# Two-layer transformer trunk: attention, convolution and scan mixers, dense and expert feed-forward

A Trainium2 kernel in Tile, and a series of changes to it. Each change is traced through the code, then its result is given.

Each layer runs `mixer`, which projects the input into attention, convolution and S5 branches, and then a feed-forward block: `dense` in the first layer, `moe` in the second. Weights stream from DRAM through a ring of [P, 2048] tiles. Many weight matmuls use high and low F32R parts, which the Scalar engine and the Vector or GpSimd engine prepare, and accumulate in PSUM banks drawn from tags such as `tr`, `acc` and `y`. In `rest`, the string `SEQ[l]` interleaves the steps of the branch generators. Tile orders reads against writes and hands out slots; `issue_after` only pins some instruction orders.

## The inputs

The reference program's inputs, by name, type and shape:

~~~text
x: float32 [1, 256, 1024]
p: float32 [2, 1, 256, 256]
positions: int32 [1, 256]
w_in: float32 [2, 1024, 2072]
w_out: float32 [2, 1024, 1024]
cmp_pe: float32 [2, 2, 32, 64]
cmp_w1: float32 [2, 2, 2048, 256]
cmp_b1: float32 [2, 2, 256]
cmp_w2: float32 [2, 2, 256, 64]
cmp_b2: float32 [2, 2, 64]
conv_w: float32 [2, 31, 256]
conv_b: float32 [2, 256]
conv_ln_g: float32 [2, 256]
conv_ln_b: float32 [2, 256]
s5_a_re: float32 [2, 16, 64]
s5_a_im: float32 [2, 16, 64]
s5_log_dt: float32 [2, 16]
s5_b_re: float32 [2, 16, 64, 16]
s5_b_im: float32 [2, 16, 64, 16]
s5_c_re: float32 [2, 16, 16, 64]
s5_c_im: float32 [2, 16, 16, 64]
s5_d: float32 [2, 256]
s5_glu_w: float32 [2, 256, 256]
s5_glu_b: float32 [2, 256]
ffn_w1: float32 [1, 1024, 2816]
ffn_w3: float32 [1, 1024, 2816]
ffn_w2: float32 [1, 2816, 1024]
moe_router: float32 [1, 1024, 8]
moe_w1: float32 [1, 8, 1024, 3584]
moe_w3: float32 [1, 8, 1024, 3584]
moe_w2: float32 [1, 8, 3584, 1024]
ple_gate_w: float32 [2, 1024, 1024]
ple_gate_b: float32 [2, 1024]
ple_proj: float32 [2, 256, 1024]
ln_g: float32 [2, 3, 1024]
ln_b: float32 [2, 3, 1024]
~~~

## The kernel

This version passes the check below. Parts that the changes do not touch are left out, as marked.

~~~python
import math
from contextlib import ExitStack, contextmanager
import concourse.bass as bass
import concourse.tile as tile
from concourse import mybir
F32 = mybir.dt.float32
F32R = mybir.dt.float32r
I32 = mybir.dt.int32
U32 = mybir.dt.uint32
AF = mybir.ActivationFunctionType
ALU = mybir.AluOpType
AX = mybir.AxisListType
P = 128
D = 1024
S = 256
TT = S // P
KT = D // P
DEPTH = 2
IN_W = 2072
D_FF = 2816
D_FFE = 3584
NE = 8
ALPHA = (2 * DEPTH) ** 0.25
LN_EPS = 1e-5
NEG = -1e30
NB = 15
_C = {}
# ... lines 28 to 32 left out
C_TOT = _cw
_L = {}
# ... lines 35 to 40 left out
L_TOT = _lw + (_lw % 2)
# ... lines 42 to 118 left out
PI_MAX = 3.1415925
LATER = ("oh", "ol", "kr", "cy", "uz", "u5")
TORD = (1, 0)
ORDER = (4, 5, 0, 1, 2, 3, 6, 7)
SEQ = ("ascawcswwwwacwcwasasssaavsaswwwaaa", "accawwswcscawwsawsasasvsawaaswawaw")
POOLW = (0, 2, 4, 6)
POOLN = ((6, 7, 8, 9), (4, 9, 10, 11))
POOLA = ((4,), (0, 1, 2, 3, 4))
RB = 4
EARLY = 8
RBN = 2
OV = 2
HB = 4
GRP = 2
SM = 64
OVF = 6
BK = 33
KCV = (1, 2)
GH = 3
RH = 7
PJ = 8
KL = 4
GK = (9, 2)
GT = ("tr", "tr", "one", "one")
GT0 = ("o", "y", "bu", "s")
CHUNKS = ((0, 1024), (1024, 1024), (2048, 1024), (3072, 512))
TP, CG, NG, NI = 4, 32, 8, 8
UW = S + TP * (NI - 1)
HALVES = [slice(0, 512), slice(512, 1024)]
THIRDS = [slice(0, 512), slice(512, 768), slice(768, 1024)]
RG = (0, 0)
RW = (0, 0)
PG = (HALVES, THIRDS)
PW = (HALVES, THIRDS)
class Trunk:
    def __init__(self, ctx, tc, a, out):
        self.tc, self.nc, self.a, self.out = tc, tc.nc, a, out
        pool = lambda name, bufs, **k: ctx.enter_context(tc.tile_pool(name=name, bufs=bufs, **k))
# ... lines 157 to 165 left out
    @contextmanager
    def after(self, *insts):
        with ExitStack() as st:
            for i in insts:
                st.enter_context(self.tc.issue_after(i.ins))
            yield
    @contextmanager
    def psum(self, name, **tags):
        with self.tc.tile_pool(name=name, bufs=1, space=bass.MemoryType.PSUM) as ps:
# ... lines 175 to 178 left out
    def bank(self, tag, name, banks=1):
        ps, tags = self.ps
        if tag == "one":
            turn = [t for t, n in tags.items() if t != "tr" for _ in range(n)]
            tag = turn[self.turn % len(turn)]
            self.turn += 1
        return ps.tile([P, 512 * banks], F32, tag=tag, name=name, bufs=tags[tag])
    def acc(self, name="acc"):
        return self.bank("acc", name, 2).rearrange("p (a b) -> p a b", a=2)
    def tr(self, name="tr"):
        return self.bank("tr", name)
    def pair(self, name, tag="one"):
        return [self.bank(tag, name) for _ in range(2)]
    def C(self, n, w, off=0):
        return self.c[:, _C[n] + off : _C[n] + off + w]
    def load(self, src, a, b):
        v = self.room(F32, "wraw")[:, : a * b].rearrange("p (a b) -> p a b", a=a)
        self.loaded = self.nc.sync.dma_start(v, src)
        return v
    def room(self, dt, name):
        pool, tag, n = self.ring[self.nload % len(self.ring)]
        self.nload += 1
        return pool.tile([P, 2048], dt, tag=tag, name=name, bufs=n)
    def turned(self, *less):
        n = self.nload % len(self.ring)
        return [r for r in self.ring[n:] + self.ring[:n] if r[:2] not in less]
    def parts(self, raw, a, b, low=None):
        nc = self.nc
        step = max(1, 1024 // b)
        for i0 in range(0, a, step):
            m = min(step, a - i0)
            n = m * b
            flat = raw[:, i0 : i0 + m].rearrange("p a b -> p (a b)")
            both = self.st.tile([P, 2, 1024], F32R, tag="hl", name="whl", bufs=HB)
            hi, lo = both[:, 0, :n], both[:, 1, :n]
            self.split(hi, lo, flat, low)
            h3, l3 = (t.rearrange("p (a b) -> p a b", a=m) for t in (hi, lo))
            for i in range(m):
                yield i0 + i, h3[:, i], l3[:, i]
    def stream(self, src, a, b):
        yield from self.parts(self.pre.pop(0) if self.pre else self.load(src, a, b), a, b)
    def lazy(self, src, a, b, k0):
        box = []
        def raw():
            if not box:
                box.append(self.load(src, a, b))
            return box[0]
# ... lines 226 to 234 left out
        return [piece(i0) for i0 in range(0, a, step)]
    def mm3(self, dst, xh, xl, wh, wl, start, stop):
        mm = self.nc.tensor.matmul
        mm(dst, xh, wh, start=start, stop=False)
        mm(dst, xl, wh, start=False, stop=False)
        return mm(dst, xh, wl, start=False, stop=stop)
    def split(self, dh, dl, src, low=None):
        h = self.hi = self.nc.scalar.activation(dh, src, AF.Copy)
        return h, (low or self.nc.vector).tensor_tensor(dl, src, dh.bitcast(F32), op=ALU.subtract)
    def split_scaled(self, hi, lo, t, f):
        self.nc.scalar.activation(hi, t, AF.Copy, scale=f)
        self.nc.vector.scalar_tensor_tensor(lo, t, f, hi.bitcast(F32), op0=ALU.mult, op1=ALU.subtract)
        return [(hi[:, i], lo[:, i]) for i in range(2)]
    def new_xT(self, dt=F32R):
        self.xh, self.xl = (self.cp.tile([P, KT, S], dt, tag=n, name=n) for n in ("xh", "xl"))
    def make_xT(self, src, tt, h):
        nc = self.nc
        ts = slice(tt * P, (tt + 1) * P)
        k4 = slice(4 * h, 4 * h + 4)
        ps = self.tr("xtr")
        for i in range(4):
            k = 4 * h + i
            self.xtr = nc.tensor.transpose(ps[:, i * P : (i + 1) * P], src[:, k * P : (k + 1) * P], self.ident)
        self.xlast = self.split(self.xh[:, k4, ts], self.xl[:, k4, ts], ps.rearrange("p (k t) -> p k t", k=4))
    def gelu(self, t, u):
        nc = self.nc
        nc.scalar.activation(t, u, AF.Square, scale=math.sqrt(0.044715))
        nc.vector.scalar_tensor_tensor(t, t, 1.0, u, op0=ALU.add, op1=ALU.mult)
        nc.scalar.activation(t, t, AF.Tanh, scale=math.sqrt(2.0 / math.pi))
    def range_reduce(self, ang, sc, ni, nf):
        nc = self.nc
# ... lines 266 to 274 left out
    def setup(self):
# ... lines 276 to 278 left out
        xT = self.st.tile([P, 2048], F32, tag="raw", name="wraw", bufs=RB).rearrange("p (k t) -> p k t", k=KT)
# ... lines 280 to 284 left out
        self.c = self.s5p.tile([P, C_TOT], F32, name="c")
        nc.sync.dma_start(self.c, a["consts"])
        sq = self.lp.tile([P, 2, D], F32, tag="lnp", name="sq", bufs=1).rearrange("p a d -> p (a d)")[:, : 5 * P]
        nc.sync.dma_start(sq, a["squares"])
        self.pos = cp.tile([P, TT], I32, name="pos")
# ... lines 290 to 293 left out
        self.eps = cp.tile([P, 1], F32, name="eps")
        nc.vector.memset(self.eps, LN_EPS)
        sqr = cp.tile([P, 5, P], F32R, name="sqr")
# ... lines 297 to 299 left out
        self.kTz = cp.tile([P, 2, 2, S], F32, tag="kTz", name="kTz")
        self.kbz = self.s5p.tile([P, 2, 16], F32, name="kbz")
        self.rcos = self.s5p.tile([P, TT, 64], F32, name="rcos")
        self.rsin = self.s5p.tile([P, TT, 64], F32, name="rsin")
    def load_x(self):
        self.x = self.xp.tile([P, TT, D], F32, tag="x", name="x")
        self.nc.sync.dma_start(self.x, self.a["x"][0].rearrange("(t p) d -> p t d", p=P))
    def layer_params(self, l, queue):
        pk = self.s5p.tile([P, L_TOT], F32, tag="pk", name="pk")
# ... lines 309 to 311 left out
    def layer_tables(self, scr, rope):
# ... lines 313 to 320 left out
        mag = self.s5p.tile([P, 8], F32, tag="mag", name="mag")
# ... lines 322 to 372 left out
        E = self.ep.tile([P, 2, 8, 256], F32, tag="E", name="E")
        tmp = spare.rearrange("p (j u b) -> p j u b", j=2, u=16)
        CT = self.s5p.tile([P, 3, 8, 32], F32, tag="CT", name="CT")
# ... lines 376 to 404 left out
    def ln_params(self, l, i, pool=None, tag="lnp", queue=None):
        t = (pool or self.lp).tile([P, 2, D], F32, tag=tag, name="lnp", bufs=1)
        (queue or self.nc.gpsimd).dma_start(t.rearrange("p a d -> p (a d)"), self.a["lnp"][l, i : i + 1, :].to_broadcast([P, 2 * D]))
        return t
    def layer_norm(self, r, fill, lnp, out, done, pieces=HALVES):
        nc, sm = self.nc, self.sm
        cols = HALVES
        st = sm.tile([P, 3, 6], F32, tag="bst", name="bst")[:, : len(pieces)]
# ... lines 413 to 417 left out
        mv = sm.tile([P, 2], F32, tag="mv", name="mv")
        nc.vector.bn_aggr(mv, st)
        rs = sm.tile([P, 1], F32, tag="rs", name="rs")
# ... lines 421 to 430 left out
    def residual(self, acc, x):
        return lambda c: self.nc.vector.scalar_tensor_tensor(x[:, c], x[:, c], ALPHA, at(acc, c), op0=ALU.mult, op1=ALU.add)
    def square_parts(self, order, raw, low):
        nc = self.nc
        out = {}
        for n, k in enumerate(order):
            if n % 2 == 0:
                both = self.st.tile([P, 2, D], F32R, tag="hl", name="whi", bufs=HB)
            hi = both[:, n % 2]
            src, lo = raw(k), low(k)
            nc.scalar.activation(hi, src, AF.Copy)
            for c in range(0, D, 512):
                (nc.gpsimd if n in POOLW else nc.vector).tensor_tensor(lo[:, c : c + 512], src[:, c : c + 512], hi[:, c : c + 512].bitcast(F32), op=ALU.subtract)
            out[k] = (hi, lo)
            yield out
    def square(self, acc, lh, ll, parts, order, bias=None, pieces=HALVES, rows=KT // 2):
        first = order[:rows]
        seq = [(k, c) for k in first for c in pieces] + [(k, c) for c in pieces for k in order[rows:]]
        for k, c in seq:
            wh, wl = parts[k]
            if bias is not None and k == order[0]:
                self.nc.tensor.matmul(at(acc, c), self.onesr[0:BK], bias[0:BK, c], start=True, stop=False)
            end = self.mm3(at(acc, c), lh(k), ll(k), wh[:, c], wl[:, c], k == order[0] and bias is None, k == order[-1])
        return end
    def mixer(self, l, mp):
        nc, a, sm = self.nc, self.a, self.sm
        xh, xl = self.xh, self.xl
        w = a["w_in"][l].rearrange("(k p) c -> p k c", p=P)
        tk = lambda tt: slice(tt * P, (tt + 1) * P)
        mm = nc.tensor.matmul
        flat = mp.tile([P, 2, 16, 2, 16], F32, tag="flat", name="flat")
        upad = mp.tile([P, 2, UW + TP], F32, tag="upad", name="upad")
# ... lines 463 to 468 left out
        def kv_columns():
            kv = [self.acc(f"kv{tt}") for tt in range(TT)]
            def mms(tt, k, wh, wl):
                for h, (c0, c1) in enumerate(((0, 512), (512, 792))):
                    m = self.mm3(kv[tt][:, h, : c1 - c0], xh[:, k, tk(tt)], xl[:, k, tk(tt)], wh[:, c0:c1], wl[:, c0:c1], k == 0, k == 7)
                return m
            held = []
            for ku in range(4):
                if ku == 2:
                    yield kv
                for kk, wh, wl in self.stream(w[:, 2 * ku : 2 * ku + 2, 512:1304], 2, 792):
                    k = 2 * ku + kk
                    late = bool(self.late)
                    m = mms(0, k, wh, wl)
                    if late:
                        held.append((k, wh, wl))
                        if k < HB - 1:
                            continue
                        self.make_late(m)
                        for h in held:
                            mms(1, *h)
                    else:
                        mms(1, k, wh, wl)
                    if cv is not None:
                        advance(cv, KCV[l])
            yield kv
        cv = None
        kvs = kv_columns()
        if l:
            next(kvs)
        za = [self.tr(f"z{i}") for i in range(3)]
        for ku in range(4):
            for kk, wh, wl in self.stream(w[:, 2 * ku : 2 * ku + 2, 1304:2072], 2, 768):
# ... lines 502 to 509 left out
        sg = mp.tile([P, 2, S], F32, tag="csg", name="csg")
        nc.scalar.activation(sg, z2[1], AF.Tanh, scale=0.5)
        nc.vector.scalar_tensor_tensor(upad[:, :, 30 : 30 + S], sg, 1.0, z2[0], op0=ALU.add, op1=ALU.mult)
        u5 = mp.tile([P, 2, S], F32, tag="u5", name="u5")
        nc.vector.tensor_copy(u5, z2[2])
        if l == 0:
            scr = self.xp.tile([P, 2048], F32, tag="pp", name="scr")
# ... lines 517 to 520 left out
        cy = mp.tile([P, 2, S], F32, tag="cy", name="cy")
# ... lines 522 to 525 left out
        kr = mp.tile([P, TT, 3, P], F32, tag="kr", name="kr")
        vv = mp.tile([P, TT, 3, P], F32, tag="vv", name="vv")
        gt = mp.tile([P, TT, 24], F32, tag="gt", name="gt")
        def rope(dst, src, tt, nb, nh):
            n = nb * nh
            m1 = mp.tile([P, 8, 64], F32, tag="s5t1", name="rm1", bufs=2)
            m2 = mp.tile([P, 8, 64], F32, tag="s5t2", name="rm2", bufs=2)
            M1 = m1[:, :n].rearrange("p (b h) d -> p b h d", b=nb)
            M2 = m2[:, :n].rearrange("p (b h) d -> p b h d", b=nb)
            cb = self.rcos[:, tt].unsqueeze(1).unsqueeze(1)
            sb = self.rsin[:, tt].unsqueeze(1).unsqueeze(1)
            nc.vector.tensor_mul(M1, src, cb.to_broadcast([P, nb, nh, 64]))
            nc.vector.tensor_mul(M2[:, :, :, 32:64], src[:, :, :, 0:32], sb[:, :, :, 0:32].to_broadcast([P, nb, nh, 32]))
            nc.vector.tensor_mul(M2[:, :, :, 0:32], src[:, :, :, 32:64], sb[:, :, :, 32:64].to_broadcast([P, nb, nh, 32]))
            return nc.vector.tensor_add(dst, M1, M2)
# ... lines 541 to 549 left out
        for ku in range(2):
            for kk, wh, wl in self.stream(w[:, 4 * ku : 4 * ku + 4, 0:512], 4, 512):
                k = 4 * ku + kk
                for tt in range(TT):
                    qlast = self.mm3(qa[tt], xh[:, k, tk(tt)], xl[:, k, tk(tt)], wh, wl, k == 0, k == 7)
            if ku == 0:
                advance(cmp, 1)
        advance(cv)
        advance(cmp, 1)
        qT = mp.tile([P, 4, S], F32, tag="qT", name="qT")
        for tt in range(TT):
            qr = mp.tile([P, 4, 2, 64], F32, tag="pT", name="qr", bufs=2)
            rlast = rope(qr.rearrange("p g v d -> p v g d"), qa[tt].rearrange("p (v g d) -> p v g d", v=2, g=4), tt, 2, 4)
            ps = self.tr("qTp")
            for g in range(4):
                nc.tensor.transpose(ps[:, g * P : (g + 1) * P], qr[:, g].rearrange("p v d -> p (v d)"), self.ident)
            qcopy = nc.scalar.activation(qT[:, :, tk(tt)], ps.rearrange("p (g t) -> p g t", g=4), AF.Copy, scale=0.125)
        ps = self.tr("kTp")
        for b in range(2):
            for tt in range(TT):
                nc.tensor.transpose(ps[:, (b * 2 + tt) * P : (b * 2 + tt + 1) * P], kr[:, tt, 1 + b], self.ident)
        p3 = ps.rearrange("p (b t) -> p b t", b=2)
        nc.scalar.activation(self.kTz[0:64, :, 0], p3[0:64], AF.Copy)
        nc.scalar.activation(self.kTz[64:128, :, 1], p3[64:128], AF.Copy)
        self.order = [qlast.ins, rlast.ins, qcopy]
        def rest():
            if l == 0:
                with self.after(self.loaded):
                    self.load_x()
                    lnp = self.ln_params(l, 0, queue=nc.sync)
            wo = a["w_out"][l].rearrange("(k p) f -> p k f", p=P)
            raws, lows = {}, {}
            def raw(k):
                u = k // 2
                if u not in raws:
                    raws[u] = self.load(wo[:, 2 * u : 2 * u + 2], 2, D)
                return raws[u][:, k % 2]
            for k in ORDER[:6:2]:
                raw(k)
            for k in ORDER[::2]:
                pool, tag, n = (self.st, "raw", RB) if len(lows) < 3 else (self.xp, "pp", 1)
                lows[k // 2] = pool.tile([P, 2, D], F32R, tag=tag, name="wlo2", bufs=n)
            raw(ORDER[6])
            gens = {"c": cmp, "s": s5, "v": self.conv(l, mp, cy, mix), "a": self.attention(l, mp, qT, cmp, vv, gt, mix)}
            sp = self.square_parts(ORDER, raw, lambda k: lows[k // 2][:, k % 2])
            parts = None
            for g in SEQ[l]:
                if g == "v":
                    advance(gens[g])
                elif g == "w":
                    parts = next(sp, parts)
                else:
                    advance(gens[g], 1)
            for g in "csva":
                advance(gens[g])
            self.new_xT()
            for parts in sp:
                pass
            pj = self.ple_proj(l, mp) if l + 1 < DEPTH else iter(())
            advance(pj, 1)
            if l:
                lnp = self.ln_params(l, 0)
            x = self.x
            for n, tt in enumerate(TORD):
                acc = [self.bank(t, f"wo{n}") for t in (("y", "bu"), ("s", "s", "o")[: len(PW[l])])[n]]
                with self.tc.issue_after(end.ins) if n else ExitStack():
                    pieces = PW[l] if n else HALVES
                    end = self.square(acc, lambda k: mix[k][0][:, tk(tt)], lambda k: mix[k][1][:, tk(tt)], parts, ORDER, None, pieces, RW[l] if n else KT // 2)
                if n:
                    with self.after(end):
                        advance(pj, PJ)
                todo = (lambda *a: self.late.append(a)) if n and l % 2 == 0 else self.make_xT
                norm = lambda: self.layer_norm(x[:, tt], self.residual(acc, x[:, tt]), lnp, x[:, tt], lambda h, c: todo(x[:, tt], tt, h), pieces)
                if n and l % 2:
                    self.last = end, norm
                else:
                    norm()
            advance(pj)
        return rest
    def compress(self, l, mp, flat, kr, vv, gt, qt):
# ... lines 630 to 635 left out
        for j, src in enumerate((kr, vv)):
# ... lines 637 to 643 left out
            cT = mp.tile([P, 2, S], F32, tag="pT", name="cT", bufs=2)
# ... lines 645 to 649 left out
            for hf in range(2):
                nc.vector.tensor_tensor(
                    flat[:, j, hf * 8 : hf * 8 + 8, :, 0:NB],
                    blk[:, :, :, hf : hf + NB, 0].rearrange("p v i n -> p i v n"),
                    col("pe", 8, j * 16 + hf * 8).unsqueeze(2).unsqueeze(3).to_broadcast([P, 8, 2, NB]),
                    op=ALU.add,
                )
        yield
        ps = self.tr("cmph")
        ws = []
        for j in range(2):
            w1 = a["cmp_w1"][l, j].rearrange("(i p) f -> p i f", p=P)
            ws.append([self.load(w1[:, u * 8 : u * 8 + 8], 8, 256) for u in range(2)])
        for i in range(0, 16, 2):
            for j in range(2):
# ... lines 665 to 668 left out
        hid = mp.tile([P, 256], F32, tag="chid", name="chid")
# ... lines 670 to 673 left out
        hk = mp.tile([P, 2, 32], F32, tag="hk", name="hk")
        hv = mp.tile([P, 2, 4, 32], F32, tag="hv", name="hv")
        ut = mp.tile([P, 2, 2, 2, 32], F32, tag="chid", name="cu")
# ... lines 677 to 696 left out
        vr = mp.tile([P, 64], F32, tag="vr", name="vr")
        nc.vector.scalar_tensor_tensor(vr, ps[:, 64:128], 0.5, col("b2v", 64), op0=ALU.mult, op1=ALU.add)
        VB = mp.tile([P, 8, 64], F32, tag="VB", name="VB")
# ... lines 700 to 710 left out
        pc = mp.tile([P, TT, 8, 16], F32, tag="pc", name="pc")
# ... lines 712 to 714 left out
        mx = sm.tile([P, TT, 8], F32, tag="cmx", name="cmx")
# ... lines 716 to 720 left out
        su = sm.tile([P, TT, 8], F32, tag="csu", name="csu")
# ... lines 722 to 730 left out
        pcT = mp.tile([P, S], F32, tag="pcT", name="pcT")
        nc.scalar.activation(pcT, ps[:, :S], AF.Copy)
        self.pcT = pcT
    def attention(self, l, mp, qT, cmp, vv, gt, mix):
# ... lines 735 to 741 left out
        for tt in TORD:
# ... lines 743 to 747 left out
            for b in range(2):
                for g0 in range(0, 4, ng):
# ... lines 750 to 754 left out
                    mx = sm.tile([P, 4], F32, tag="mx", name="mx", bufs=3)[:, :nh]
                    nc.vector.tensor_reduce(mx, s3, axis=AX.X, op=ALU.max, negate=True)
                    p = mp.tile([P, 1024 if item % 3 == 2 else 512], F32, tag="flat" if item % 3 == 2 else "p", name="p", bufs=1 if item % 3 == 2 else 2)[:, :512].rearrange("p (h k) -> p h k", h=nh)
                    su = sm.tile([P, 4], F32, tag="su", name="su", bufs=3)[:, :nh]
# ... lines 759 to 772 left out
                    pT = mp.tile([P, 512], F32, tag="pT", name="pT", bufs=2)
# ... lines 774 to 780 left out
            if oh is None:
                oh, ol = (mp.tile([P, 4, S], F32R, tag=t, name=t) for t in ("oh", "ol"))
                mix[0:4] = [(oh[:, g], ol[:, g]) for g in range(4)]
            self.split(oh[:, :, tk(tt)], ol[:, :, tk(tt)], o.rearrange("p (g t) -> p g t", g=4))
    def conv_taps(self, l, mp, upad, y):
# ... lines 786 to 788 left out
        u = [mp.tile([P, half, UW], F32, tag=t, name="cu4") for t in ("oh", "ol")]
# ... lines 790 to 805 left out
    def conv(self, l, mp, y, mix):
# ... lines 807 to 815 left out
        sq = mp.tile([P, 2, S], F32, tag="csg", name="csq")
# ... lines 817 to 820 left out
        rs = mp.tile([P, 2, UW + TP], F32, tag="upad", name="crs")[:, 0, :S]
# ... lines 822 to 826 left out
        o = mp.tile([P, 2, S], F32, tag="csg", name="co")
        nc.scalar.activation(o, y, AF.Tanh, scale=0.5)
        nc.vector.scalar_tensor_tensor(o, o, 1.0, y, op0=ALU.add, op1=ALU.mult)
        mix[4:6] = self.split_scaled(*(mp.tile([P, 2, S], F32R, tag=t, name=n) for t, n in (("kr", "ch"), ("cy", "cl"))), o, 0.5)
    def s5_layer(self, l, mp, u5, mix):
        nc = self.nc
        col = self.col
        mag, CT, E = self.s5t
        mm = nc.tensor.matmul
        BT = col("BT", 512).rearrange("p (t k s) -> p t k s", t=2, k=2)
        glu = col("glu", 512).rearrange("p (k c) -> p k c", k=2)
        y = self.bank("y", "ya").rearrange("p (c t) -> p c t", c=2)
        self.new_xT(F32)
        for ct in range(2):
            hs = []
            for q in range(4):
                j = 4 * ct + q
                r = slice(q * 32, q * 32 + 32)
                ps = self.bank("bu", "bu").rearrange("p (k t) -> p k t", k=2)
                with self.tc.issue_after(self.order[0]):
                    for k in range(2):
                        mm(ps[:, k], BT[r, ct, k], u5[r, ct], start=True, stop=True)
                eb = lambda k: E[:, k, j].unsqueeze(1).to_broadcast([P, 2, S])
                t1 = mp.tile([P, 2, S], F32, tag="s5t1", name="s5t1", bufs=2)
                t2 = mp.tile([P, 2, S], F32, tag="s5t2", name="s5t2", bufs=2)
                with self.tc.issue_after(self.order[1]):
                    nc.vector.tensor_mul(t1, ps, eb(0))
                    nc.vector.tensor_mul(t2, ps, eb(1))
                nc.vector.tensor_add(t1[:, 0], t1[:, 0], t2[:, 1])
                nc.vector.tensor_sub(t1[:, 1], t1[:, 1], t2[:, 0])
                mb = mag[:, j : j + 1].to_broadcast([P, S])
                h = mp.tile([P, 2, S], F32, tag="s5h", name="s5h", bufs=2)
                for k in range(2):
                    nc.vector.tensor_tensor_scan(h[:, k], mb, t1[:, k], 0.0, op0=ALU.mult, op1=ALU.add)
                ea, es = (t[:, 2 * q : 2 * q + 2] for t in (self.xh, self.xl))
                (nc.gpsimd if j in POOLA[l] else nc.vector).tensor_tensor(ea, h, eb(0), op=ALU.mult)
                nc.gpsimd.tensor_tensor(es, h, eb(1), op=ALU.mult)
                hs.append(((0, ea[:, 0]), (1, es[:, 1]), (2, ea[:, 1]), (2, es[:, 0])))
                if q < 3:
                    yield
            for n in range(4):
                for q in range(4):
                    var, src = hs[q][n]
                    mm(y[q * 32 : q * 32 + 32, ct], CT[:, var, 4 * ct + q], src, start=(n == 0), stop=(n == 3))
            yield
        z = u5
        for ct in range(2):
            nc.vector.scalar_tensor_tensor(z[:, ct], u5[:, ct], col("s5_d", 1, ct), y[:, ct], op0=ALU.mult, op1=ALU.add)
        t = mp.tile([P, 2, S], F32, tag="s5t2", name="s5g", bufs=2)
        self.gelu(t, z)
        nc.vector.scalar_tensor_tensor(z, t, 1.0, z, op0=ALU.add, op1=ALU.mult)
        ps = self.bank("bu", "glu").rearrange("p (c t) -> p c t", c=2)
        sg = mp.tile([P, 2, S], F32, tag="s5t1", name="s5sg", bufs=2)
# ... lines 880 to 884 left out
        sp = mp.tile([P, 4, S], F32R, tag="uz", name="sp")
        mix[6:8] = self.split_scaled(sp[:, 0:2], sp[:, 2:4], z, 0.25)
    def ple_proj(self, l, mp):
        nc, a = self.nc, self.a
        n = 2 * S
        def split(raw, hi, lo):
            nc.scalar.activation(hi, raw, AF.Copy)
            nc.gpsimd.tensor_tensor(lo, raw, hi.bitcast(F32), op=ALU.subtract)
            return hi, lo
        raw = mp.tile([P, 2, UW + TP], F32, tag="upad", name="pin").rearrange("p a b -> p (a b)")[:, :n]
        nc.sync.dma_start(raw.rearrange("p (k t) -> p k t", k=2), a["pT"][l].rearrange("(k p) t -> p k t", p=P))
        pin = mp.tile([P, 2, n], F32R, tag="qT", name="ps")
        ph, pl = (t.rearrange("p (k t) -> p k t", k=2) for t in split(raw, pin[:, 0], pin[:, 1]))
        w = {}
        for tag, k, h in (("s5h", 0, 0), ("flat", 0, 1), ("pT", 1, 0), ("p", 1, 1)):
            raw = mp.tile([P, n], F32, tag=f"s5t{k + 1}", name="pwr", bufs=2)
            nc.sync.dma_start(raw, a["ple_proj"][l, k * P : (k + 1) * P, h * n : (h + 1) * n])
            if tag == "flat":
                both = mp.tile([P, 2, n], F32R, tag=tag, name="pw")
                to = both[:, 0], both[:, 1]
            else:
                to = [mp.tile([P, n], F32R, tag=tag, name="pw", bufs=2) for _ in range(2)]
            w[k, h] = split(raw, *to)
        yield
        self.pp = self.xp.tile([P, TT, D], F32, tag="pp", name="pp")
# ... lines 910 to 920 left out
    def ple_late(self, l):
        a = self.a
        n = 2 * S
        self.ring, self.nload = self.turned((self.xp, "pp")), 0
        self.pp = self.xp.tile([P, TT, D], F32, tag="pp", name="pp")
        pT = list(self.parts(self.load(a["pT"][l].rearrange("(k p) t -> p k t", p=P), 2, S), 2, S, self.nc.gpsimd))
        w = list(self.parts(self.load(a["ple_proj"][l].rearrange("(k p) f -> p k f", p=P), 2, D), 2, D, self.nc.gpsimd))
        yield
        for tt in range(TT):
            ts = slice(tt * P, (tt + 1) * P)
            for h in range(2):
                hs = slice(h * 512, (h + 1) * 512)
                ps = self.bank("one", "pp")
                for (k, ph, pl), (_, wh, wl) in zip(pT, w):
                    self.mm3(ps, ph[:, ts], pl[:, ts], wh[:, hs], wl[:, hs], k == 0, k == 1)
                self.nc.scalar.activation(self.pp[:, tt, hs], ps, AF.Copy, scale=0.5)
                yield
    def ple_load(self, l):
        w = self.a["ple_gate_w"][l].rearrange("(k p) f -> p k f", p=P)
        return (self.load(w[:, 2 * u : 2 * u + 2], 2, D) for u in range(4))
    def ple_bias(self, l, raw, out):
        nc = self.nc
        src = self.a["ple_gate_b"][l : l + 1, :]
        nc.gpsimd.memset(raw[0:BK], 0.0)
        for r in (0, BK - 1):
            nc.gpsimd.dma_start(raw[r : r + 1], src)
        nc.gpsimd.tensor_copy(out[0:BK], raw[0:BK])
        lo = slice(BK - 1, BK)
        nc.gpsimd.tensor_tensor(out[lo], raw[lo], out[lo].bitcast(F32), op=ALU.subtract)
        return out
    def ple_gate(self, l, raws, low, normed, bias, lnp):
        nc = self.nc
        x = self.x
        sp = self.square_parts(range(KT), lambda k: raws[k // 2][:, k % 2], low)
        for k in range(KT):
            with self.after(*normed) if k >= GK[l] else ExitStack():
                parts = next(sp)
        for tt in range(TT):
            ts = slice(tt * P, (tt + 1) * P)
            pieces = PG[l] if tt else HALVES
            acc = [self.bank("one", "pg") for _ in pieces]
            with self.tc.issue_after(end.ins) if tt else ExitStack():
                end = self.square(acc, lambda k: self.xh[:, k, ts], lambda k: self.xl[:, k, ts], parts, range(KT), bias, pieces, RG[l] if tt else KT // 2)
            e = self.pp[:, tt]
            def fill(c):
                g = at(acc, c)
                nc.scalar.activation(g, g, AF.Tanh, scale=0.5)
                nc.vector.scalar_tensor_tensor(e[:, c], g, 1.0, e[:, c], op0=ALU.add, op1=ALU.mult)
                nc.vector.scalar_tensor_tensor(e[:, c], x[:, tt, c], ALPHA, e[:, c], op0=ALU.mult, op1=ALU.add)
            def done(h, c):
                if l == DEPTH - 1:
                    nc.sync.dma_start(self.out[0, ts, c], x[:, tt, c])
                elif tt:
                    self.late.append((x[:, tt], tt, h))
                else:
                    self.make_xT(x[:, tt], tt, h)
            self.layer_norm(e, fill, lnp, x[:, tt], done, pieces)
    def dense(self, l, fp):
# ... lines 979 to 981 left out
        NK = D_FF // P
        hh = fp.tile([P, NK, S], F32R, tag="hh", name="hh")
        hl = fp.tile([P, NK, S], F32R, tag="hl", name="hl")
        ts = lambda tt: slice(tt * P, (tt + 1) * P)
        c0 = 0
        while c0 < D_FF:
# ... lines 988 to 1003 left out
            h = fp.tile([P, TT, 512], F32, tag="h", name="h", bufs=2)
# ... lines 1005 to 1016 left out
            if c0 == 1024 and l + 1 < DEPTH:
                self.layer_params(l + 1, nc.gpsimd)
                with self.tc.issue_after(si.ins), self.tc.issue_after(mu.ins):
                    advance(self.layer_tables(fp.tile([P, 2 * D], F32, tag="scr", name="scr"), False))
# ... lines 1021 to 1032 left out
        bias = self.ple_bias(l, fp.tile([P, TT, 512], F32, tag="h", name="gb", bufs=2).rearrange("p a b -> p (a b)"), fp.tile([P, D], F32R, tag="gbr", name="gbr"))
        normed = [self.layer_norm(x[:, tt], self.residual(acc[tt], x[:, tt]), lnp, x[:, tt], lambda h, c: self.make_xT(x[:, tt], tt, h)) for tt in range(TT)]
        low = [fp.tile([P, 4, D], F32R, tag=t, name="glo") for t in ("hh", "hl")]
        self.ple_gate(l, raws, lambda k: low[k // 4][:, k % 4], normed[0], bias, self.ln_params(l, 2))
    def moe(self, l, mp):
# ... lines 1038 to 1043 left out
        comb = mp.tile([P, TT, NE], F32, name="comb")
        self.ring.append((mp, "raw", 1))
        self.pre = [self.load(*s) for s in self.expert_loads(j, 0)[:EARLY]]
        th = mp.tile([P, TT, D], F32R, tag="th", name="th")
        tl = mp.tile([P, TT, D], F32R, tag="tl", name="tl")
        y = self.x
        slots = self.slot
        Da = self.cp.tile([P, 2, TT, 2, P], F32R, tag="kTz", name="Dm")
        def one_hot(e, tt):
# ... lines 1053 to 1055 left out
            return Dm[:, tt].rearrange("p i s -> p (i s)")
        def split(tt):
            nc.scalar.activation(th[:, tt], self.x[:, tt], AF.Copy)
            return nc.gpsimd.tensor_tensor(tl[:, tt], self.x[:, tt], th[:, tt].bitcast(F32), op=ALU.subtract)
        def weights():
            wt = mp.tile([P, TT, 2], F32, name="rwt")
            den = mp.tile([P, TT], F32, name="rden")
# ... lines 1063 to 1073 left out
        A, B = TORD
# ... lines 1075 to 1104 left out
        cnt = mp.tile([P, NE], F32, name="cnt")
        nc.vector.tensor_copy(cnt, ps[:, 0:NE])
        cint = mp.tile([1, 1 + NE], I32, name="cint")
        nc.vector.tensor_copy(cint[:, 1:], cnt[0:1])
        advance(got)
        cmax = mp.tile([P, 1], F32, name="cmax")
# ... lines 1111 to 1113 left out
        rank2 = mp.tile([P, TT, NE], F32, name="rank2")
# ... lines 1115 to 1119 left out
        def norm(tt):
            normed.append(self.layer_norm(y[:, tt], None, lnp, y[:, tt], lambda h, c: self.make_xT(y[:, tt], tt, h)))
            return normed[-1]
        normed = []
        def pair(e):
            advance(self.gather(th, tl, [one_hot(e, tt) for tt in range(TT)], S, GT))
        for e in range(NE):
            if e == OVF:
# ... lines 1128 to 1131 left out
                self.pre = [self.load(*s) for s in self.expert_loads(j, e)[: len(main)]]
                self.ring, self.nload = [ov] * ov[2], 0
                pre, self.pre = self.pre, []
                self.overflow(j, mp, Da[:, e // 2 % 2], cint, th, tl, rank, sel, comb, y)
                self.ring, self.pre, self.nload = main + self.ring, pre, len(main)
                pair(e)
            Dm = Da[:, e // 2 % 2]
            es = ts(e % 2)
            De = [Dm[:, tt, e % 2] for tt in range(TT)]
            D2 = mp.tile([P, TT, P], F32, tag="D2", name="D2")
            for tt in range(TT):
                nc.vector.tensor_scalar(D2[:, tt], slots, rank2[:, tt, e : e + 1], sel[:, tt, e : e + 1], op0=ALU.is_equal, op1=ALU.mult)
            ce = [comb[:, tt, e : e + 1] for tt in range(TT)]
            n = nc.tensor.value_load(cint[0:1, e + 1 : e + 2], min_val=0, max_val=S)
            ahead = (lambda: pair(e + 1)) if e % 2 and e + 1 not in (OVF, NE) else None
            last = e == NE - 1
            self.expert(mp, self.expert_loads(j, e), n, self.xh[:, :, es], De, [D2[:, tt] for tt in range(TT)], ce, y, ahead, norm if last else None)
            if e == NE - 2:
                lnp = self.ln_params(l, 1, mp, "tl")
                more = mp.tile([P, 2, D], F32R, tag="th", name="more")
                bias = self.ple_bias(l, mp.tile([P, D], F32, tag="h2", name="gb"), more[:, 0])
        advance(self.ple_late(l))
        raws = list(self.ple_load(l))
        low = [t[:, i] for t in [self.room(F32R, "glo").rearrange("p (a d) -> p a d", a=2) for _ in range(4)] for i in range(2)]
        lnp = self.ln_params(l, 2, mp, "tl")
        self.ple_gate(l, raws, lambda k: low[k], normed[0], bias, lnp)
    def expert_loads(self, j, e):
        w = [self.a[nm][j, e].rearrange("(k p) f -> p k f", p=P) if isinstance(e, int) else self.a[nm][j, bass.ds(e, 1)].rearrange("o (k p) f -> p (o k) f", p=P) for nm in ("moe_w1", "moe_w3", "moe_w2")]
        out = []
        for c0, cw in CHUNKS:
            ku = 2048 // cw
            out += [(v[:, u * ku : (u + 1) * ku, c0 : c0 + cw], ku, cw) for v in w[:2] for u in range(KT // ku)]
        return out + [(w[2][:, 2 * u : 2 * u + 2], 2, D) for u in range(D_FFE // P // 2)]
    def gather(self, th, tl, Dm, n, tags):
        nc = self.nc
        banks = [self.bank(t, "xe") for t in tags]
        for tt in TORD:
            if tt == TORD[1]:
                self.xh = xe = self.cp.tile([P, KT, S], F32, tag="xh", name="xe")
            for k in range(KT):
                ps, at = banks[k // 2], k % 2 * n
                for src in (th, tl):
                    first, last = (k % 2, tt, src) == (0, TORD[0], th), (k % 2, tt, src) == (1, TORD[1], tl)
                    self.gmm = nc.tensor.matmul(ps[:, at : at + n], src[:, tt, k * P : (k + 1) * P], Dm[tt], start=first, stop=last)
                if k % 2 and tt == TORD[1]:
                    v = ps[:, : 2 * n].rearrange("p (k s) -> p k s", k=2)
                    if k % 4 == 1:
                        nc.scalar.activation(xe[:, k - 1 : k + 1, :n], v, AF.Copy)
                    else:
                        nc.vector.tensor_copy(xe[:, k - 1 : k + 1, :n], v)
                if tt == TORD[0] and k in (GH, KT - 1):
                    yield
    def flush(self):
        while self.todo:
            self.todo.pop(0)()
# ... lines 1187 to 1195 left out
    def expert(self, mp, loads, n, xe, Dm, D2, comb, y, ahead=None, done=None):
# ... lines 1197 to 1200 left out
        rows = (slice(0, SM), slice(P - SM, P))
        def pair(name):
            acc = self.pair(name)
            if n is not None:
                for h in range(2):
                    nc.vector.memset(acc[h][rows[1 - h]], 0.0)
            return acc
        hts = []
        def turn(ci, hw, hbs):
            nb = hw // P
            ht = mp.tile([P, 2 * nb, P], F32, tag=f"h{ci}", name="ht", bufs=1)
# ... lines 1212 to 1221 left out
        DT = []
        for ci, (c0, cw) in enumerate(CHUNKS):
# ... lines 1224 to 1240 left out
            for h in range(2):
                hb = mp.tile([P, 512], F32, tag="hb", name="hb", bufs=2)
# ... lines 1243 to 1246 left out
            if ci == 0:
                def turn_slots():
                    t = mp.tile([P, 2, TT, P], F32R, tag="DT", name="DT", bufs=1)
# ... lines 1250 to 1256 left out
        NK = D_FFE // P
# ... lines 1258 to 1271 left out
        for h in range(2):
            ot = mp.tile([P, 2, 512], F32R, tag=f"h{h}", name="ot", bufs=1)
            self.split(ot[:, 0], ot[:, 1], acc[h])
            ots.append(ot)
        def scatter():
            normed = ()
            if done:
                self.ring, self.nload = self.turned((self.cp, "xl")), 0
                self.new_xT()
            for tt in range(TT):
                sc = self.pair("sc")
                for h in range(2):
                    hs = slice(h * 512, (h + 1) * 512)
                    mm(sc[h], DT[0][:, h, tt], ots[h][:, 0], start=True, stop=False)
                    mm(sc[h], DT[0][:, h, tt], ots[h][:, 1], start=False, stop=True)
                    with self.after(*normed):
                        nc.vector.scalar_tensor_tensor(y[:, tt, hs], sc[h], comb[tt], y[:, tt, hs], op0=ALU.mult, op1=ALU.add)
                if done:
                    normed = done(tt)[1:]
# ... lines 1291 to 1294 left out
    def overflow(self, j, mp, Dm, cint, th, tl, rank, sel, comb, y):
        nc, tc, a, sm = self.nc, self.tc, self.a, self.sm
        most = nc.values_load(cint[0:1, 0:1], min_val=0, max_val=S)
        with tc.If(most > P, preferred_fallthrough_block=False):
            num = mp.tile([P, 1], F32, name="num")
            nc.vector.memset(num, 0.0)
            with tc.For_i(0, NE, 1) as e:
                here = nc.values_load(cint[0:1, bass.ds(e + 1, 1)], min_val=0, max_val=S)
                with tc.If(here > P):
                    oe = sm.tile([P, NE], F32, tag="oe", name="oe")
                    nc.vector.tensor_scalar(oe, self.slot[:, :NE], num, None, op0=ALU.is_equal)
                    cols = sm.tile([P, 3, TT], F32, tag="oc", name="oc")
                    for q, src in enumerate((rank, sel, comb)):
                        t = sm.tile([P, TT, NE], F32, tag="ot", name="ot")
                        nc.vector.tensor_tensor(t, src, oe.unsqueeze(1).to_broadcast([P, TT, NE]), op=ALU.mult)
                        nc.vector.tensor_reduce(cols[:, q], t, axis=AX.X, op=ALU.add)
                    nc.vector.tensor_scalar(cols[:, 0], cols[:, 0], -float(P), None, op0=ALU.add)
                    for tt in range(TT):
                        nc.vector.tensor_scalar(Dm[:, tt, 0], self.slot, cols[:, 0, tt : tt + 1], cols[:, 1, tt : tt + 1], op0=ALU.is_equal, op1=ALU.mult)
                    D2 = [Dm[:, tt, 0] for tt in range(TT)]
                    advance(self.gather(th, tl, D2, P, GT))
                    self.expert(mp, self.expert_loads(j, e), None, self.xh[:, :, :P], D2, [v.bitcast(F32) for v in D2], [cols[:, 2, tt : tt + 1] for tt in range(TT)], y)
                nc.vector.tensor_scalar(num, num, 1.0, None, op0=ALU.add)
    def make_late(self, *after):
        with self.after(*after):
            while self.late:
                self.make_xT(*self.late.pop(0))
    def run(self):
        tc, nc = self.tc, self.nc
        pool = lambda n: tc.tile_pool(name=n, bufs=1)
# ... lines 1325 to 1330 left out
    def router_load(self, l):
        rr = self.s5p.tile([P, KT, NE], F32, tag="rr", name="rr")
        self.router = self.sm.tile([P, KT, 2 * NE], F32R, tag="rw", name="rw", bufs=1)
# ... lines 1334 to 1337 left out
    def route_tiles(self):
        t = lambda n, w, dt=F32: self.sm.tile([P, TT, w], dt, tag=n, name=n, bufs=1)
# ... lines 1340 to 1364 left out
    def mix(self, l):
        if l % 2:
            self.router_load(l)
        pool = lambda n: self.tc.tile_pool(name=f"{n}{l}", bufs=1)
# ... lines 1369 to 1375 left out
    def rest(self, l, ffn):
        pool = lambda n: self.tc.tile_pool(name=f"{n}{l}", bufs=1)
        with self.open, pool("ra") as ra, pool("re") as re, pool("rd") as rd, pool("rb") as rb, pool("th") as th:
            if l % 2:
                self.ring = [(rb, "raw", RBN)] * RBN + [(self.st, "raw", RB)] * RB + [(self.xp, "pp", 1), (ra, "raw", 1)]
                self.ring += [(self.st, "hl", HB)] * HB + [(self.cp, "xl", 1)]
                self.ring += [(re, "raw", 2)] * 2
                self.nload = len(self.ring) - 2
                self.over = (rd, "raw", OV)
                self.ring += [self.over] * OV
            with pool("ff") as fp:
                ffn(l, Shared(fp, th, ("th", "tl")))
def at(acc, c):
    return acc[(0, None, 1, 2)[c.start // 256]][:, : c.stop - c.start]
class Shared:
    def __init__(self, pool, other, tags):
        self.pool, self.other, self.tags = pool, other, tags
    def tile(self, *args, **kw):
        return (self.other if kw.get("tag") in self.tags else self.pool).tile(*args, **kw)
def advance(gen, n=None):
    while n is None or n > 0:
        try:
            next(gen)
        except StopIteration:
            return
        if n is not None:
            n -= 1
def body(tc, a, out):
    with ExitStack() as ctx:
        Trunk(ctx, tc, a, out).run()
def kernel(**inputs):
# ... lines 1407 to 1412 left out
    for name, arr in lay_out(inputs).items():
        arrays[f"in_{name}_dram"] = arr
        aps[name] = nc.dram_tensor(f"in_{name}_dram", arr.shape, _mybir.dt.from_np(arr.dtype), kind="ExternalInput").ap()
    out = nc.dram_tensor("out_0_dram", (1, S, D), F32, kind="ExternalOutput").ap()
# ... lines 1417 to 1421 left out
~~~

## The check

Each version is built for the chip and then run in the instruction-level simulator with its race detector on. The run must end, and the outputs must be finite and agree with the reference within bounds. A version can fail by a data race (a PSUM bank conflict among them), a semaphore race, a deadlock, NaN or inf, wrong values, a read of memory that it has not written, or a refusal by the build. The simulator fills memory that was never written with NaN and refuses most reads of bytes that still belong to an earlier tile. Tile gives a tile its slot at its first write; tiles of one tag take their slots in the order in which the code first writes them, while other ready work may be reordered; a deadlock over slots is found when the kernel is built.

## Change 1, to the kernel above

This one passes the check and is taken as given; a later change starts from it.

~~~diff
--- before.py
+++ after.py
@@ -255,7 +255,11 @@
         for i in range(4):
             k = 4 * h + i
             self.xtr = nc.tensor.transpose(ps[:, i * P : (i + 1) * P], src[:, k * P : (k + 1) * P], self.ident)
-        self.xlast = self.split(self.xh[:, k4, ts], self.xl[:, k4, ts], ps.rearrange("p (k t) -> p k t", k=4))
+        v = ps.rearrange("p (k t) -> p k t", k=4)
+        if self.xl is None:
+            self.xlast = [nc.scalar.activation(self.xh[:, k4, ts], v, AF.Copy)]
+        else:
+            self.xlast = self.split(self.xh[:, k4, ts], self.xl[:, k4, ts], v)
     def gelu(self, t, u):
         nc = self.nc
         nc.scalar.activation(t, u, AF.Square, scale=math.sqrt(0.044715))
@@ -447,10 +451,14 @@
         first = order[:rows]
         seq = [(k, c) for k in first for c in pieces] + [(k, c) for c in pieces for k in order[rows:]]
         for k, c in seq:
-            wh, wl = parts[k]
             if bias is not None and k == order[0]:
                 self.nc.tensor.matmul(at(acc, c), self.onesr[0:BK], bias[0:BK, c], start=True, stop=False)
-            end = self.mm3(at(acc, c), lh(k), ll(k), wh[:, c], wl[:, c], k == order[0] and bias is None, k == order[-1])
+            start, stop = k == order[0] and bias is None, k == order[-1]
+            if len(parts[k]) == 1:
+                end = self.nc.tensor.matmul(at(acc, c), lh(k), parts[k][0][:, c], start=start, stop=stop)
+            else:
+                wh, wl = parts[k]
+                end = self.mm3(at(acc, c), lh(k), ll(k), wh[:, c], wl[:, c], start, stop)
         return end
     def mixer(self, l, mp):
         nc, a, sm = self.nc, self.a, self.sm
~~~

## Change 2, on top of change 1

~~~diff
--- before.py
+++ after.py
@@ -131,14 +131,14 @@
 HB = 4
 GRP = 2
 SM = 64
-OVF = 6
+OVF = 1
 BK = 33
 KCV = (1, 2)
 GH = 3
 RH = 7
 PJ = 8
 KL = 4
-GK = (9, 2)
+GK = (9,)
 GT = ("tr", "tr", "one", "one")
 GT0 = ("o", "y", "bu", "s")
 CHUNKS = ((0, 1024), (1024, 1024), (2048, 1024), (3072, 512))
@@ -245,6 +245,8 @@
         self.nc.scalar.activation(hi, t, AF.Copy, scale=f)
         self.nc.vector.scalar_tensor_tensor(lo, t, f, hi.bitcast(F32), op0=ALU.mult, op1=ALU.subtract)
         return [(hi[:, i], lo[:, i]) for i in range(2)]
+    def new_whole_xT(self):
+        self.xh, self.xl = self.cp.tile([P, KT, S], F32, tag="xh", name="xw"), None
     def new_xT(self, dt=F32R):
         self.xh, self.xl = (self.cp.tile([P, KT, S], dt, tag=n, name=n) for n in ("xh", "xl"))
     def make_xT(self, src, tt, h):
@@ -931,16 +933,16 @@
         n = 2 * S
         self.ring, self.nload = self.turned((self.xp, "pp")), 0
         self.pp = self.xp.tile([P, TT, D], F32, tag="pp", name="pp")
-        pT = list(self.parts(self.load(a["pT"][l].rearrange("(k p) t -> p k t", p=P), 2, S), 2, S, self.nc.gpsimd))
-        w = list(self.parts(self.load(a["ple_proj"][l].rearrange("(k p) f -> p k f", p=P), 2, D), 2, D, self.nc.gpsimd))
+        pT = self.load(a["pT"][l].rearrange("(k p) t -> p k t", p=P), 2, S)
+        w = self.load(a["ple_proj"][l].rearrange("(k p) f -> p k f", p=P), 2, D)
         yield
         for tt in range(TT):
             ts = slice(tt * P, (tt + 1) * P)
             for h in range(2):
                 hs = slice(h * 512, (h + 1) * 512)
                 ps = self.bank("one", "pp")
-                for (k, ph, pl), (_, wh, wl) in zip(pT, w):
-                    self.mm3(ps, ph[:, ts], pl[:, ts], wh[:, hs], wl[:, hs], k == 0, k == 1)
+                for k in range(2):
+                    self.nc.tensor.matmul(ps, pT[:, k, ts], w[:, k, hs], start=(k == 0), stop=(k == 1))
                 self.nc.scalar.activation(self.pp[:, tt, hs], ps, AF.Copy, scale=0.5)
                 yield
     def ple_load(self, l):
@@ -959,10 +961,13 @@
     def ple_gate(self, l, raws, low, normed, bias, lnp):
         nc = self.nc
         x = self.x
-        sp = self.square_parts(range(KT), lambda k: raws[k // 2][:, k % 2], low)
-        for k in range(KT):
-            with self.after(*normed) if k >= GK[l] else ExitStack():
-                parts = next(sp)
+        if low is None:
+            parts = [(raws[k // 2][:, k % 2],) for k in range(KT)]
+        else:
+            sp = self.square_parts(range(KT), lambda k: raws[k // 2][:, k % 2], low)
+            for k in range(KT):
+                with self.after(*normed) if k >= GK[l] else ExitStack():
+                    parts = next(sp)
         for tt in range(TT):
             ts = slice(tt * P, (tt + 1) * P)
             pieces = PG[l] if tt else HALVES
@@ -1142,7 +1147,6 @@
                 pre, self.pre = self.pre, []
                 self.overflow(j, mp, Da[:, e // 2 % 2], cint, th, tl, rank, sel, comb, y)
                 self.ring, self.pre, self.nload = main + self.ring, pre, len(main)
-                pair(e)
             Dm = Da[:, e // 2 % 2]
             es = ts(e % 2)
             De = [Dm[:, tt, e % 2] for tt in range(TT)]
@@ -1151,7 +1155,7 @@
                 nc.vector.tensor_scalar(D2[:, tt], slots, rank2[:, tt, e : e + 1], sel[:, tt, e : e + 1], op0=ALU.is_equal, op1=ALU.mult)
             ce = [comb[:, tt, e : e + 1] for tt in range(TT)]
             n = nc.tensor.value_load(cint[0:1, e + 1 : e + 2], min_val=0, max_val=S)
-            ahead = (lambda: pair(e + 1)) if e % 2 and e + 1 not in (OVF, NE) else None
+            ahead = (lambda: pair(e + 1)) if e % 2 and e + 1 != NE else None
             last = e == NE - 1
             self.expert(mp, self.expert_loads(j, e), n, self.xh[:, :, es], De, [D2[:, tt] for tt in range(TT)], ce, y, ahead, norm if last else None)
             if e == NE - 2:
@@ -1160,9 +1164,8 @@
                 bias = self.ple_bias(l, mp.tile([P, D], F32, tag="h2", name="gb"), more[:, 0])
         advance(self.ple_late(l))
         raws = list(self.ple_load(l))
-        low = [t[:, i] for t in [self.room(F32R, "glo").rearrange("p (a d) -> p a d", a=2) for _ in range(4)] for i in range(2)]
         lnp = self.ln_params(l, 2, mp, "tl")
-        self.ple_gate(l, raws, lambda k: low[k], normed[0], bias, lnp)
+        self.ple_gate(l, raws, None, normed[0], bias, lnp)
     def expert_loads(self, j, e):
         w = [self.a[nm][j, e].rearrange("(k p) f -> p k f", p=P) if isinstance(e, int) else self.a[nm][j, bass.ds(e, 1)].rearrange("o (k p) f -> p (o k) f", p=P) for nm in ("moe_w1", "moe_w3", "moe_w2")]
         out = []
@@ -1170,12 +1173,14 @@
             ku = 2048 // cw
             out += [(v[:, u * ku : (u + 1) * ku, c0 : c0 + cw], ku, cw) for v in w[:2] for u in range(KT // ku)]
         return out + [(w[2][:, 2 * u : 2 * u + 2], 2, D) for u in range(D_FFE // P // 2)]
-    def gather(self, th, tl, Dm, n, tags):
+    def gather(self, th, tl, Dm, n, tags, into=None):
         nc = self.nc
         banks = [self.bank(t, "xe") for t in tags]
         for tt in TORD:
             if tt == TORD[1]:
-                self.xh = xe = self.cp.tile([P, KT, S], F32, tag="xh", name="xe")
+                if into is None:
+                    into = self.xh = self.cp.tile([P, KT, S], F32, tag="xh", name="xe")
+                xe = into
             for k in range(KT):
                 ps, at = banks[k // 2], k % 2 * n
                 for src in (th, tl):
@@ -1284,8 +1289,7 @@
         def scatter():
             normed = ()
             if done:
-                self.ring, self.nload = self.turned((self.cp, "xl")), 0
-                self.new_xT()
+                self.new_whole_xT()
             for tt in range(TT):
                 sc = self.pair("sc")
                 for h in range(2):
@@ -1320,7 +1324,7 @@
                     for tt in range(TT):
                         nc.vector.tensor_scalar(Dm[:, tt, 0], self.slot, cols[:, 0, tt : tt + 1], cols[:, 1, tt : tt + 1], op0=ALU.is_equal, op1=ALU.mult)
                     D2 = [Dm[:, tt, 0] for tt in range(TT)]
-                    advance(self.gather(th, tl, D2, P, GT))
+                    advance(self.gather(th, tl, D2, P, GT, self.xh))
                     self.expert(mp, self.expert_loads(j, e), None, self.xh[:, :, :P], D2, [v.bitcast(F32) for v in D2], [cols[:, 2, tt : tt + 1] for tt in range(TT)], y)
                 nc.vector.tensor_scalar(num, num, 1.0, None, op0=ALU.add)
     def make_late(self, *after):
~~~

The change moves the MoE layer's last projections to unsplit fp32 operands, runs `overflow` before expert 1, and lets its gather write into the current `self.xh` without a second `pair(e)`. Two things are to be checked: whether `overflow` leaves intact the columns of `self.xh` and `Da` that expert 1 reads, and whether the ring slots behind `pT`, `w` and `raws` stay held until their matmuls finish.

At `e == 1`, `Da[:, e // 2 % 2]` is `Da[:, 0]`; expert 1 reads `Dm[:, tt, 1]` of it and, through `es`, the second 128 columns of `self.xh`. Of `Da`, `overflow` writes only `Dm[:, tt, 0]`. Its `gather` gets `n = P` and the current `self.xh`, so its copies go to `xe[:, k - 1 : k + 1, :n]`, columns 0 to 127. Both are expert 0's half, whose readers stand earlier, and Tile holds the writes until those reads are done. `self.xh` is not rebound, so expert 1 finds its own half unchanged. `ahead` then gathers pairs 2, 4 and 6.

`pT`, `w` and four `raws` take six successive ring places; `low` asks for none now. Tile releases a tile only after all its accessors: the matmuls of `ple_late`, and the gate matmuls of both `tt`. No `load` follows `raws`, so nothing reuses their slots. `new_whole_xT` makes `self.xh` F32 like `raws`, so operand dtypes match, and the one-element branch of `square` never calls `ll` on the absent `self.xl`.

Verdict: it passes the check.

Result: the version passed the check.

## Change 3, to the kernel above

~~~diff
--- before.py
+++ after.py
@@ -923,16 +923,16 @@
         n = 2 * S
         self.ring, self.nload = self.turned((self.xp, "pp")), 0
         self.pp = self.xp.tile([P, TT, D], F32, tag="pp", name="pp")
-        pT = list(self.parts(self.load(a["pT"][l].rearrange("(k p) t -> p k t", p=P), 2, S), 2, S, self.nc.gpsimd))
-        w = list(self.parts(self.load(a["ple_proj"][l].rearrange("(k p) f -> p k f", p=P), 2, D), 2, D, self.nc.gpsimd))
+        pT = self.load(a["pT"][l].rearrange("(k p) t -> p k t", p=P), 2, S)
+        w = self.load(a["ple_proj"][l].rearrange("(k p) f -> p k f", p=P), 2, D)
         yield
         for tt in range(TT):
             ts = slice(tt * P, (tt + 1) * P)
             for h in range(2):
                 hs = slice(h * 512, (h + 1) * 512)
                 ps = self.bank("one", "pp")
-                for (k, ph, pl), (_, wh, wl) in zip(pT, w):
-                    self.mm3(ps, ph[:, ts], pl[:, ts], wh[:, hs], wl[:, hs], k == 0, k == 1)
+                for k in range(2):
+                    self.nc.tensor.matmul(ps, pT[:, k, ts], w[:, k, hs], start=(k == 0), stop=(k == 1))
                 self.nc.scalar.activation(self.pp[:, tt, hs], ps, AF.Copy, scale=0.5)
                 yield
     def ple_load(self, l):
@@ -951,10 +951,13 @@
     def ple_gate(self, l, raws, low, normed, bias, lnp):
         nc = self.nc
         x = self.x
-        sp = self.square_parts(range(KT), lambda k: raws[k // 2][:, k % 2], low)
-        for k in range(KT):
-            with self.after(*normed) if k >= GK[l] else ExitStack():
-                parts = next(sp)
+        if low is None:
+            parts = [(raws[k // 2][:, k % 2],) for k in range(KT)]
+        else:
+            sp = self.square_parts(range(KT), lambda k: raws[k // 2][:, k % 2], low)
+            for k in range(KT):
+                with self.after(*normed) if k >= GK[l] else ExitStack():
+                    parts = next(sp)
         for tt in range(TT):
             ts = slice(tt * P, (tt + 1) * P)
             pieces = PG[l] if tt else HALVES
~~~

The change makes `ple_late` multiply the loaded `pT` and `w` directly in fp32, and gives `ple_gate` a branch with one-element `parts` when `low` is None. Two things are to be checked: whether every caller of `ple_gate` hands `square` entries that it can unpack, and whether the ring and `hl` slots still come free in order now that `pT` and `w` live until the matmuls of `ple_late`.

`ple_gate` has two callers: `dense` passes `lambda k: low[k // 4][:, k % 4]` and `moe` passes `lambda k: low[k]`. Neither is None, so both take the `else` arm, where `square_parts` stores `out[k] = (hi, lo)` for all `KT` = 8 entries. `wh, wl = parts[k]` in `square` therefore unpacks two elements each time, and the one-element list is never built.

`pT` and `w` come from `load`, both F32, and feed eight matmuls: two `tt`, two `h`, with `k` = 0 opening and `k` = 1 closing a group of 512 columns in one bank. Each bank is freed by the `activation` into `self.pp`. All of this is written inside `advance(self.ple_late(l))`, before `raws`, `low` and the `hl` tiles of `square_parts` are requested. A later request that falls on a slot of `pT` or `w` waits only on earlier work. The three `whl` tiles that `parts` took from `hl` are gone, and the requests of `ple_gate` are unchanged, so no circle of slots arises.

Verdict: it passes the check.

Result: the version passed the check.

## Change 4, on top of change 2

~~~diff
--- before.py
+++ after.py
@@ -1147,6 +1147,7 @@
                 pre, self.pre = self.pre, []
                 self.overflow(j, mp, Da[:, e // 2 % 2], cint, th, tl, rank, sel, comb, y)
                 self.ring, self.pre, self.nload = main + self.ring, pre, len(main)
+                pair(e)
             Dm = Da[:, e // 2 % 2]
             es = ts(e % 2)
             De = [Dm[:, tt, e % 2] for tt in range(TT)]
@@ -1155,7 +1156,7 @@
                 nc.vector.tensor_scalar(D2[:, tt], slots, rank2[:, tt, e : e + 1], sel[:, tt, e : e + 1], op0=ALU.is_equal, op1=ALU.mult)
             ce = [comb[:, tt, e : e + 1] for tt in range(TT)]
             n = nc.tensor.value_load(cint[0:1, e + 1 : e + 2], min_val=0, max_val=S)
-            ahead = (lambda: pair(e + 1)) if e % 2 and e + 1 != NE else None
+            ahead = (lambda: pair(e + 1)) if e % 2 and e + 1 not in (OVF, NE) else None
             last = e == NE - 1
             self.expert(mp, self.expert_loads(j, e), n, self.xh[:, :, es], De, [D2[:, tt] for tt in range(TT)], ce, y, ahead, norm if last else None)
             if e == NE - 2:
~~~

The change calls `pair(e)` again after `overflow` and keeps `ahead` from gathering the pair that starts at `OVF`. Two things are to be checked: whether `pair(e)` at `e == OVF` places expert `e` in the columns of `self.xh` and the half of `Da` that `es` and `e % 2` select, and whether each later pair is gathered before its first expert reads `self.xh`.

`OVF` is 1, so the added call is `pair(1)`. `pair` gathers two experts into the 256 columns of a fresh `self.xh`. The calls `pair(e + 1)` for odd `e` show the layout: the expert named by the argument is read from half 0 and its successor from half 1, by `ts(e % 2)` and `Dm[:, tt, e % 2]`. With argument 1, by the same layout, expert 1 lands in half 0 and expert 2 in half 1. The loop body still has `e` = 1, so `es` and `De` select half 1, which holds expert 2's tokens and one-hots. `expert_loads(j, e)`, `rank2`, `sel`, `n` and `ce` remain expert 1's. Expert 1's weights thus multiply expert 2's rows, and `scatter` adds the product to `y` with expert 1's `comb`.

For odd `e`, `e + 1` is even and never equals `OVF`, so `ahead` still gathers pairs 2, 4 and 6 during experts 1, 3 and 5. Experts 2 to 7 read their own columns. Expert 1's contribution alone is wrong, with no race and no unwritten read.

Verdict: it gives wrong values.

Result: the version gave wrong values.

~~~text
output 0 (1, 256, 1024): relative error 3.308e-02 (under 2e-2 is asked for); farthest at (0, 136, 569): -0.1466151773929596 for -1.0293980836868286
~~~
